# A change to a kernel

A Trainium2 kernel in raw Bass. Each change is traced through the code before it is run; then its result is given, and at the end why.

## The inputs

From the reference program:

~~~python
D_MODEL = 2048
BATCH = 1
SEQ = 256
DEPTH = 1
CHUNK = 64
Q_BLOCK = 128
MEM_LEN = 256
EPS = 1e-6
MIX_WIDTH = D_MODEL
ATTN_WIDTH = MIX_WIDTH // 2
DA_HEAD_DIM = 64
DA_HEADS = ATTN_WIDTH // (2 * DA_HEAD_DIM)
RNN_WIDTH = MIX_WIDTH - ATTN_WIDTH
RNN_BLOCKS = 8
RNN_BLOCK = RNN_WIDTH // RNN_BLOCKS
CONV_WIDTH = 4
RG_C = 8.0
X_HEADS = 4
X_HEAD_DIM = 128
X_WIDTH = X_HEADS * X_HEAD_DIM
D_FF = -(-8 * D_MODEL // (3 * 256)) * 256
IN_WIDTH = 3 * ATTN_WIDTH + 2 * RNN_WIDTH
NUM_BUCKETS = 32
MAX_DISTANCE = 1024
kernel_name = 'hybrid_diffattn_rglru_memxattn_layer'
~~~

The reference program's inputs, by name, type and shape:

~~~text
x: float32 [1, 256, 2048]
mem: float32 [1, 256, 2048]
rel_bias: float32 [32, 8]
attn_norm: float32 [1, 2048]
w_in: float32 [1, 2048, 5120]
da_q_norm: float32 [1, 64]
da_k_norm: float32 [1, 64]
da_lambda_q1: float32 [1, 64]
da_lambda_k1: float32 [1, 64]
da_lambda_q2: float32 [1, 64]
da_lambda_k2: float32 [1, 64]
da_subln: float32 [1, 128]
conv_w: float32 [1, 4, 1024]
conv_b: float32 [1, 1024]
gate_a_w: float32 [1, 8, 128, 128]
gate_a_b: float32 [1, 1024]
gate_x_w: float32 [1, 8, 128, 128]
gate_x_b: float32 [1, 1024]
rg_lambda: float32 [1, 1024]
rnn_out_norm: float32 [1, 1024]
w_out: float32 [1, 2048, 2048]
xattn_norm: float32 [1, 2048]
mem_norm: float32 [1, 2048]
xq_w: float32 [1, 2048, 512]
xk_w: float32 [1, 2048, 512]
xv_w: float32 [1, 2048, 512]
xq_norm: float32 [1, 128]
xk_norm: float32 [1, 128]
xo_w: float32 [1, 512, 2048]
ffn_norm: float32 [1, 2048]
w_gate_up: float32 [1, 2048, 11264]
w_down: float32 [1, 5632, 2048]
~~~

## The kernel

This version passes the check below. Parts that the changes do not touch are left out, as marked.

~~~python
from contextlib import ExitStack
import concourse.bass as bass
import concourse.mybir as mybir
import numpy as np
F32 = mybir.dt.float32
F32R = mybir.dt.float32r
BF16 = mybir.dt.bfloat16
ALU = mybir.AluOpType
ACT = mybir.ActivationFunctionType
AX = mybir.AxisListType.X
P = 128
D, S, M = 2048, 256, 256
TB = S // P
KD = D // P
AW, RW = 1024, 1024
RT = RW // P
H, DH = 8, 64
CONV = 4
RG_C = 8.0
XH, XD = 4, 128
# ... lines 21 to 29 left out
KT, NB = 2, 512
RING = 4
KC = KD // KT
G_Q, G_K, G_V, G_XR, G_YR, G_OA, G_OR, G_XK, G_XQ, G_XV, G_XO, G_GU = 0, 2, 4, 6, 8, 10, 14, 18, 19, 20, 21, 25
GROUPS = [("w_in", j * NB, 0, KD) for j in range(10)]
# ... lines 35 to 37 left out
GROUPS += [("xo_w", j * NB, 0, XH) for j in range(4)]
# ... lines 39 to 45 left out
FIRST = [_group.index(g) for g in range(len(GROUPS))]
LAST = [len(_group) - 1 - _group[::-1].index(g) for g in range(len(GROUPS))]
CEND = len(CHUNKS)
CGU, CDOWN = FIRST[G_GU], FIRST[G_DOWN]
PC = 2 * KC
# ... lines 51 to 56 stand in the diff
PV = [q + 9 for q in QK]
# ... lines 58 to 76 stand in the diff
_steps += [(c, ("tok", g, u)) for g, c in TOK.items() for u in range(2)]
_steps += [(c, ("at", h)) for h, c in enumerate(AT)]
# ... lines 79 to 81 left out
_steps += [(c, ("mem", j)) for j, c in enumerate(MT)]
_steps += [(CROSS, ("xp", h)) for h in range(XH)]
# ... lines 84 to 87 left out
LG = {("lam",): (1, 0), ("sumsq",): (0, 16)}
LG |= {("bias", h): (h % 2, h // 2 + h % 2) for h in range(H)}
LG |= {("qk", h, comp): (comp, 4 + comp + h) for h in range(H) for comp in range(2)}
LG |= {("gate", g): (g % 2, 12 + g // 2 + g % 2) for g in range(RT)}
LG |= {("xqk", h): (h % 2, 17 + h // 2) for h in range(XH)}
SS_ACT = ["x", "o0", "o1", "o2", "o3", "o4", "o5", "o6", "o7", "x2", "mem", "x3"]
SS_DVE = ["t0", "t1", "t2", "t3", f"t{G_XK}", f"t{G_XQ}"]
# ... lines 95 to 118 left out
C_AP, C_AN, C_SUB, C_QG, C_XQG, C_NLAM, C_EL, C_PROD, C_LAMS = 0, 8, 16, 17, 18, 19, 20, 22, 23
# ... lines 120 to 136 left out
def build(nc, A, out):
    scratch = nc.dram_tensor("bias_rows", (H * P * PITCH,), F32, kind="Internal").ap()
    with ExitStack() as ctx:
        def sb(name, shape, dt=F32, on=ctx):
            return on.enter_context(nc.sbuf_tensor(name, shape, dt))
        def sem(name):
            return ctx.enter_context(nc.semaphore(name))
        xres = sb("xres", [P, TB, D])
        xT_hi, xT_lo = sb("xT_hi", [P, KD, S], F32R), sb("xT_lo", [P, KD, S], F32R)
# ... lines 146 to 149 left out
        tok = sb("tok", [P, 2, TB, NB])
# ... lines 151 to 154 left out
        dcol = sb("dcol", [P, 80])
        ss, rs, ms, parts = sb("ss", [P, 106]), sb("rs", [P, 106]), sb("ms", [P, 106]), sb("parts", [P, 32])
        neghalf = sb("neghalf", [P, 16])
        sm = sb("sm", [P, 2, 20])
        with ExitStack() as early:
            xrT = sb("xrT", [P, RT, S + CONV - 1], on=early)
            xc, ga, gx = (sb(n, [P, RT, S], on=early) for n in ("xc", "ga", "gx"))
            assert RT * (4 * S + CONV - 1) <= 2 * KD * S + 64
        with ExitStack() as late:
            x2T_hi, x2T_lo = sb("x2T_hi", [P, KD, S], F32R, late), sb("x2T_lo", [P, KD, S], F32R, late)
# ... lines 165 to 167 left out
            yT = sb("yT", [P, RT, S], on=late)
# ... lines 169 to 173 left out
            kT, bias = sb("kT", [P, H, S], on=late), sb("bias", [P, H, S], on=late)
# ... lines 175 to 182 left out
            kmT, vm = sb("kmT", [P, XH, M], on=late), sb("vm", [P, TB, NB], on=late)
            qmT = kT[:, 0:XH, :]
            xp = yT[:, :, :].rearrange("p (h b) k -> p h b k", b=TB)
            xpT = qT[:, :, :].rearrange("p (h b) q -> p h b q", b=TB)
        with ExitStack() as ffn:
            hT_hi, hT_lo = sb("hT_hi", [P, KF, S], F32R, ffn), sb("hT_lo", [P, KF, S], F32R, ffn)
        acc = [ctx.enter_context(nc.psum_tensor(f"acc{i}", [P, NB], F32)) for i in range(4)]
        trp = [ctx.enter_context(nc.psum_tensor(f"trp{i}", [P, NB], F32)) for i in range(2)]
        lgp = [ctx.enter_context(nc.psum_tensor(f"lgp{i}", [P, NB], F32)) for i in range(2)]
        w_loaded = [sem(f"w_loaded{i}") for i in range(RING)]
        hi_ready, lo_ready, w_used = sem("hi_ready"), sem("lo_ready"), sem("w_used")
        acc_free = [sem(f"acc_free{i}") for i in range(2)]
        tr_done, tr_free = ([sem(f"{n}{i}") for i in range(2)] for n in ("tr_done", "tr_free"))
        lg_done, lg_free = ([sem(f"{n}{i}") for i in range(2)] for n in ("lg_done", "lg_free"))
# ... lines 197 to 201 left out
        relbb_ready, prod_ready, cols_ready = (
            sem(n) for n in ("relbb_ready", "prod_ready", "cols_ready"))
        spl_ready, dcol_ready = sem("spl_ready"), sem("dcol_ready")
        hi_x, hi_mem, hi_r, hi_o, hi_x2, hi_xo, hi_x3, hi_ff = (
            sem(f"hi_{n}") for n in ("x", "mem", "r", "o", "x2", "xo", "x3", "ff"))
        r_ready, xo_ready = sem("r_ready"), sem("xo_ready")
# ... lines 208 to 213 left out
        xmax, xweighed, xpv_done = (sem(n) for n in ("xmax", "xweighed", "xpv_done"))
# ... lines 215 to 223 left out
        def rscol(key, j=0):
            k = SCOL[key][0] + j
            return rs[:, k:k + 1]
        def o_place(u, b):
            return sg[:, b, u * 2 * P:(u + 1) * 2 * P] if u < 2 else on[:, u - 2, b, :]
        def banks(g):
            return acc[2 * (g % 2):2 * (g % 2) + 2]
        def free_after(g):
            return g // 2 + 1
        block = ctx.enter_context(nc.Block())
        @block.sync
        def _(sp):
# ... lines 236 to 239 left out
            def quarter(dst, name, j, loaded):
                sp.dma_start(dst[:, :, j * NB:(j + 1) * NB], blocks(A[name])[:, :, j * NB:(j + 1) * NB]).then_inc(loaded, 16)
# ... lines 242 to 273 left out
        def _(pool):
# ... lines 275 to 287 left out
            pool.memset(xrT[:, :, 0:CONV - 1], 0.0).then_inc(padded, 1)
# ... lines 289 to 321 left out
            for key in RS:
                if key == "t2":
                    pool.wait_ge(bias_out[0], 16 * H // 2)
                    pool.wait_ge(bias_out[1], 16 * H // 2)
                    moved = scratch[:].rearrange("(h m) -> h m", m=P * PITCH)[:, P - 1:P - 1 + P * (PITCH - 1)]\
                        .rearrange("h (p m) -> p h m", m=PITCH - 1)[:, :, 0:S]
                    pool.dma_start(bias[:, :, :], moved).then_inc(bias_in, 16)
                if key == "t3":
                    pool.wait_ge(bias_in, 16)
                    pool.memset(bias[0:64, :, S - 64:S], MASKED).then_inc(masked, 1)
                factors(key)
        @block.tensor
        def _(pe):
# ... lines 335 to 380 left out
            def before(c):
                g, t = CHUNKS[c]
                if c == FIRST[g] and g >= 2:
                    pe.wait_ge(acc_free[g % 2], g // 2)
                if g == G_Q:
                    tr_taken(("x", t // 2))
                if g == G_OA:
# ... lines 388 to 390 left out
                if g == G_XK:
                    tr_taken(("mem", t // 2))
# ... lines 393 to 399 stand in the diff
                w = GROUPS[g][0]
                if w == "w_out" and t < RT:
                    return oT_hi, oT_lo
                return (x2T_hi, x2T_lo) if w in ("xq_w", "xo_w") else (xT_hi, xT_lo)
            def steps(c):
# ... lines 405 to 410 left out
                if c in XT:
                    turn_res("x", XT.index(c))
                if c == LAMBDA:
                    pe.wait_ge(prod_ready, 1)
                    bank, done = lg_bank(("lam",))
# ... lines 416 to 422 stand in the diff
                    g = GATES.index(c)
                    pe.wait_ge(conv_done, g + 1)
                    pe.wait_ge(gates_in, 32)
                    bank, done = lg_bank(("gate", g))
                    pe.matmul(bank[:, 0:S], gaw[:, g, :], xc[:, g, :], start=True, stop=True)
                    pe.matmul(bank[:, S:2 * S], gxw[:, g, :], xc[:, g, :], start=True, stop=True).then_inc(done, 1)
                if c == SUMSQ:
                    pe.wait_ge(sq_ready, 2)
                    bank, done = lg_bank(("sumsq",))
                    for b, t in [(b, t) for b in range(TB) for t in range(RT)]:
# ... lines 433 to 435 left out
                for g, at in TOK.items():
                    if c == at:
                        if f"t{g}" not in SS_DVE:
                            pe.wait_ge(acc_free[g % 2], free_after(g))
# ... lines 440 to 466 left out
                if c in PV:
# ... lines 468 to 471 left out
                    pe.wait_ge(acc_free[g % 2], free_after(g))
# ... lines 473 to 477 left out
                if c in OT:
# ... lines 479 to 482 left out
                    for k in range(2):
                        for b in range(TB):
                            tr = pe.transpose(bank[:, (k * TB + b) * P:(k * TB + b + 1) * P],
                                              o_place(u, b)[:, k * P:(k + 1) * P], ident[:, :])
                    tr.then_inc(done, 1)
                if c in X2T:
                    g = G_OR + X2T[c]
                    pe.wait_ge(acc_free[g % 2], free_after(g))
                    turn_res("x2", 2 * X2T[c])
                    turn_res("x2", 2 * X2T[c] + 1)
                if c in MT:
                    turn_res("mem", MT.index(c))
                if c in X3T:
                    g = G_XO + X3T[c]
                    pe.wait_ge(acc_free[g % 2], free_after(g))
                    turn_res("x3", 2 * X3T[c])
# ... lines 499 to 508 stand in the diff
                bank, done = lg_bank(("xqk", h))
                for b in range(TB):
# ... lines 511 to 517 stand in the diff
                    for b in range(TB):
# ... lines 519 to 529 stand in the diff
            def chunk(c):
                g, t = CHUNKS[c]
                before(c)
# ... lines 533 to 535 left out
                group_chunk(hi, lo, [t, t + 1], c % RING, banks(g), c == FIRST[g], c == LAST[g]).then_inc(w_used, 1)
            for c in range(CGU):
                chunk(c)
                steps(c)
                if c == CROSS - 1:
                    cross_scores(0)
                    cross_scores(1)
                if c == CROSS:
                    cross()
            def turn_h(i):
                pe.wait_ge(acc_free[0], i + free_after(G_GU + 1))
# ... lines 547 to 554 left out
            def pair(i, peeled):
                for cc in range(PC):
                    if peeled:
                        before(CGU + cc)
                    if cc == 0 and not peeled:
                        pe.wait_ge(acc_free[1], i + (free_after(G_GU) - 1))
                    if cc == KC:
                        pe.wait_ge(acc_free[0], i + (free_after(G_GU + 1) - 1))
# ... lines 563 to 574 left out
            for c in range(CDOWN, CEND):
                g, t = CHUNKS[c]
                if t == 0 and g < G_DOWN + 2:
                    pe.wait_ge(acc_free[g % 2], g // 2)
# ... lines 579 to 593 left out
        def _(act):
# ... lines 595 to 597 left out
            act.activation(dcol[:, C_WARM:C_WARM + 1], ones[:, 0:1], ACT.Copy).then_inc(act_s, mine.one())
            def take(key):
                b, r = TR[key]
                act.wait_ge(tr_done[b], r + 1)
                return trp[b], tr_free[b]
            def take_lg(key):
                b, r = LG[key]
                act.wait_ge(lg_done[b], r + 1)
                return lgp[b], lg_free[b]
            def group_done(g):
                act.wait_ge(w_used, LAST[g] + 1)
            def gained(key, j, hi, gain, done):
                bank, _ = take((key, j))
                for k in range(2):
                    o = act.activation(hi[:, 2 * j + k, :], bank[:, k * S:(k + 1) * S], ACT.Copy, scale=col(gain, 2 * j + k))
                o.then_inc(done, 1)
            def squares(key, j):
# ... lines 615 to 617 left out
                for b in range(TB):
                    act.wait_ge(act_s, mine.n)
                    a = PCOL[key] + 2 * j + b
                    o = act.activation(sg[:, 0, :], src[:, b, j * NB:(j + 1) * NB], ACT.Square, accum_out=parts[:, a:a + 1])
                    if (j, b) == (3, TB - 1):
# ... lines 623 to 625 left out
            def to_tok(g, key):
                group_done(g)
                act.wait_ge(rs_ready, order(key, RS))
                before = [k for k in TOK if k < g and k % 2 == g % 2]
                if before:
                    for u in range(2):
                        b, r = TR[("tok", max(before), u)]
                        act.wait_ge(tr_done[b], r + 1)
                for b in range(TB):
                    o = act.activation(tok[:, g % 2, b, :], banks(g)[b][:, :], ACT.Copy, scale=rscol(key, b))
                o.then_inc(acc_free[g % 2], 1)
            def recurrent(c):
                for g in range(G_XR, G_OA):
                    if c == TOK[g] + 2:
                        for u in range(2):
                            bank, free = take(("tok", g, u))
                            f = g % 2 * 4 + 2 * u
                            dst = xrT[:, f:f + 2, CONV - 1:] if g < G_YR else yT[:, f:f + 2, :]
                            act.activation(dst, bank[:, :].rearrange("p (f t) -> p f t", f=2), ACT.Copy)\
                               .then_inc(free, 1)
                if c == QK[-1] + 2:
                    act.wait_ge(w_used, QK[-1] + 2)
                    act.dma_start(gaw[:, :, :], A["gate_a_w"][0].rearrange("g i j -> i g j")).then_inc(gates_in, 16)
                    act.dma_start(gxw[:, :, :], A["gate_x_w"][0].rearrange("g i j -> i g j")).then_inc(gates_in, 16)
                if c - 2 in GATES:
                    g = GATES.index(c - 2)
                    bank, free = take_lg(("gate", g))
                    act.activation(ga[:, g, :], bank[:, 0:S], ACT.Sigmoid, bias=col("gate_a_b", g))
                    act.activation(gx[:, g, :], bank[:, S:2 * S], ACT.Sigmoid, bias=col("gate_x_b", g)).then_inc(free, 1)
                for hf in range(2):
                    at = slice(4 * hf, 4 * hf + 4)
                    c0 = TOK[G_XR + hf] + 2
                    if c == c0 + 1:
                        for u in range(2):
                            b, r = TR[("tok", G_XR + hf, u)]
                            act.wait_ge(tr_free[b], r + 1)
                        act.wait_ge(padded, 1)
                    if c0 + 1 <= c < c0 + 5:
                        f = 4 * hf + c - c0 - 1
                        act.activation(xc[:, f, :], xrT[:, f, CONV - 1:], ACT.Identity, bias=col("conv_b", f),
                                       scale=col("conv_w", (CONV - 1) * RT + f)).then_inc(conv0, 1)
# ... lines 667 to 676 left out
                    if c == c0 + 13:
                        act.wait_ge(var, hf + 1)
                        act.activation(gx[:, at, :], xrT[:, at, 0:S], ACT.Sqrt).then_inc(root, 1)
                    if c == GELU[hf]:
# ... lines 681 to 683 left out
                        act.activation(yT[:, at, :], yT[:, at, :], ACT.Gelu_apprx_tanh).then_inc(gelu_done, 1)
                if c == SUMSQ + 1:
                    bank, free = take_lg(("sumsq",))
                    a = SCOL["r"][0]
                    act.activation(ss[:, a:a + TB], bank[:, 0:TB], ACT.Copy).then_inc(free, 1)
                if c in R_OUT:
                    j = R_OUT.index(c)
                    act.wait_ge(sq_ready, j + 1)
                    for f in range(4 * j, 4 * j + 4):
                        act.activation(xT_hi[:, RT + f, :], yT[:, f, :], ACT.Copy, scale=col("rnn_out_norm", f)).then_inc(hi_r, 1)
            def heads(c):
                if c - 3 in QK:
# ... lines 696 to 701 left out
                    for comp in range(2):
                        for n, at in ((0, slice(0, P)), (1, slice(P, P + S))):
                            i = 2 * comp + n
                            o = act.activation(pr[:, comp, at], lg[:, comp, at], ACT.Exp, bias=s[:, 4 + i:5 + i],
                                               accum_out=s[:, 8 + i:9 + i])
                    o.then_inc(exped, 1)
                if c - 2 in AT:
                    h = AT.index(c - 2)
                    bank, free = take(("at", h))
# ... lines 711 to 713 left out
                    act.activation(aT[:, h % 2, :], bank[:, 0:384], ACT.Copy).then_inc(free, 1)
                if c - 2 in PV:
                    h = PV.index(c - 2)
                    bank, _ = take(("pv", h))
                    a = SCOL[f"o{h}"][0]
                    for b in range(TB):
                        o = act.activation(o_place(h // 2, b)[:, h % 2 * P:(h % 2 + 1) * P], bank[:, b * P:(b + 1) * P], ACT.Square,
                                           accum_out=ss[:, a + b:a + b + 1])
                    o.then_inc(ss_act, 1)
                if c - 3 in PV:
                    h = PV.index(c - 3)
                    act.wait_ge(rs_ready, order(f"o{h}", RS))
                    bank, free = take(("pv", h))
                    for b in range(TB):
                        o = act.activation(o_place(h // 2, b)[:, h % 2 * P:(h % 2 + 1) * P], bank[:, b * P:(b + 1) * P], ACT.Copy,
                                           scale=rscol(f"o{h}", b))
                    o.then_inc(free, 1)
                if c - 2 in OT:
                    u = OT.index(c - 2)
                    bank, _ = take(("o", u))
                    act.wait_ge(w_used, QK[-1] + 2)
                    act.wait_ge(scored, H)
                    act.activation(oT_hi[:, 2 * u:2 * u + 2, :], bank[:, :].rearrange("p (f t) -> p f t", f=2), ACT.Copy,
                                   scale=dc(C_SUB)).then_inc(hi_o, 1)
            def heads_of_qk(c):
                for g in range(G_Q, G_V):
                    if c == TOK[g] + 2:
                        for u in range(2):
                            bank, free = take(("tok", g, u))
                            f = g % 2 * 4 + 2 * u
# ... lines 744 to 766 stand in the diff
                    act.wait_ge(cols_ready, 1)
                    act.activation(dcol[:, C_ABS:C_ABS + 8], cols[:, VEC["rg_lambda"]:VEC["rg_lambda"] + 8], ACT.Abs)\
                       .then_inc(act_s, mine.one())
                    act.wait_ge(act_s, mine.n)
                    act.activation(dcol[:, C_E:C_E + 8], dcol[:, C_ABS:C_ABS + 8], ACT.Exp, scale=-1.0)\
                       .then_inc(spl_ready, 1)
                if c == LAMBDA + 1:
                    bank, free = take_lg(("lam",))
                    act.activation(dcol[:, C_EL:C_EL + 2], bank[:, 0:2], ACT.Exp).then_inc(free, 1)
                if c in X_SQ:
                    j = X_SQ.index(c)
                    act.wait_ge(x_in[j], 16)
                    squares("x", j)
                if MEM_SQ <= c < MEM_SQ + 4:
# ... lines 781 to 787 stand in the diff
                    if c == LAST[g] + 3:
                        act.wait_ge(ss_dve, len(SS_DVE))
                        act.wait_ge(acc_free[g % 2], free_after(g))
                        squares("x3", g - G_XO)
                if c - 2 in BIAS_ROWS:
                    h = BIAS_ROWS.index(c - 2)
                    bank, free = take_lg(("bias", h))
                    if h >= 2:
                        act.wait_ge(bias_out[h % 2], 16 * (h // 2))
                    act.activation(bias_row[h % 2][:, 0:REL + 1], bank[:, 0:REL + 1], ACT.Copy).then_inc(free, 1)
                if c - 3 in BIAS_ROWS:
                    h = BIAS_ROWS.index(c - 3)
                    b, r = LG[("bias", h)]
                    act.wait_ge(lg_free[b], r + 1)
# ... lines 802 to 808 stand in the diff
                        group_done(g)
                        for b in range(TB):
                            o = act.activation(v[:, b, (g - G_V) * NB:(g - G_V + 1) * NB], banks(g)[b][:, :], ACT.Copy,
                                               scale=rscol("x", b))
                        o.then_inc(acc_free[g % 2], 1)
# ... lines 814 to 821 stand in the diff
                        act.activation(qmT[:, 2 * u:2 * u + 2, :], bank[:, :].rearrange("p (f t) -> p f t", f=2), ACT.Copy,
                                       scale=dc(C_XQG)).then_inc(free, 1)
                if c == TOK[G_XK] + 2:
                    for u in range(2):
                        bank, free = take(("tok", G_XK, u))
# ... lines 827 to 833 stand in the diff
                    if c == at + 1:
                        gained("x3", 2 * j, xT_hi, "ffn_norm", hi_x3)
                        gained("x3", 2 * j + 1, xT_hi, "ffn_norm", hi_x3)
            for c in range(CGU):
# ... lines 838 to 840 left out
                act.activation(w_hi[:, c % RING], raw[:, c % RING], ACT.Copy).then_inc(hi_ready, 1)
                if c < KC:
                    if c == 0:
                        b, r = TR[("gain",)]
# ... lines 845 to 850 stand in the diff
                for u in range(2):
                    act.wait_ge(tr_done[u], i + (TR_FF[u] + 1))
                    t = (PAIRS - 1) * 4 + 2 * u if last else i * 4 + 2 * u
                    dst = hT_hi[:, t:t + 2, :] if last else hT_hi[:, bass.ds(t, 2), :]
                    act.activation(dst, trp[u][:, :].rearrange("p (f t) -> p f t", f=2), ACT.Copy).then_inc(hi_ff, 1)
            def pair(i, peeled):
                for cc in range(PC):
                    act.wait_ge(w_loaded[cc % RING], i * (16 * PC // RING) + 16 * ((CGU + cc) // RING + 1))
                    act.wait_ge(w_used, i * PC + (CGU + cc - RING + 1))
                    act.activation(w_hi[:, cc % RING], raw[:, cc % RING], ACT.Copy).then_inc(hi_ready, 1)
# ... lines 861 to 864 left out
                    if cc == KC + 1:
# ... lines 866 to 868 left out
                        else:
                            act.wait_ge(acc_free[0], i + (free_after(G_GU + 1) - 1))
                        for b in range(TB):
                            o = act.activation(sg[:, b, :], banks(G_GU)[b][:, :], ACT.Silu, scale=rscol("x3", b))
                        o.then_inc(acc_free[1], 1)
# ... lines 874 to 881 left out
            for c in range(CDOWN, CEND):
                act.wait_ge(w_loaded[c % RING], 16 * (c // RING + 1))
                act.wait_ge(w_used, c - RING + 1)
                act.activation(w_hi[:, c % RING], raw[:, c % RING], ACT.Copy).then_inc(hi_ready, 1)
# ... lines 886 to 894 left out
        def _(dve):
            mine = Count()
            def take(key):
                b, r = TR[key]
                dve.wait_ge(tr_done[b], r + 1)
                return trp[b], tr_free[b]
            def gained_lo(key, j, hi, lo, gain, hi_done):
                b, r = TR[(key, j)]
                dve.wait_ge(hi_done, j + 1)
                for k in range(2):
                    t = 2 * j + k
                    o = dve.scalar_tensor_tensor(out=lo[:, t, :], in0=trp[b][:, k * S:(k + 1) * S], scalar=col(gain, t),
                                                 in1=hi[:, t, :].bitcast(F32), op0=ALU.mult, op1=ALU.subtract)
                o.then_inc(tr_free[b], 1)
            def norm_sums(g, n):
                dve.wait_ge(acc_free[g % 2], free_after(g))
                key = f"t{g}"
                a, width, _ = SCOL[key]
                dve.tensor_tensor(sg[:, :, :], tok[:, g % 2], tok[:, g % 2], ALU.mult).then_inc(dve_s, mine.one())
# ... lines 914 to 916 left out
            def norm(g, n):
# ... lines 918 to 920 left out
                t = tok[:, g % 2].rearrange("p b (h n) -> p (b h) n", n=n)
                dve.tensor_tensor(t, t, rs[:, a:a + width].unsqueeze(2).broadcast_to([P, width, n]), ALU.mult)\
                   .then_inc(tok_normed, 1)
            def gains():
                bank, free = take(("gain",))
                dve.tensor_copy(cols0[:, :], bank[:, 0:NV0]).then_inc(free, 1)
                b, r = TR[("gain",)]
                dve.wait_ge(free, r + 1)
            def setup():
                dve.wait_ge(const_ready, 1)
                bank, free = take(("vec",))
                dve.tensor_copy(cols[:, :], bank[:, 0:NV1 + NV2]).then_inc(free, 1)
                b, r = TR[("vec",)]
                dve.wait_ge(free, r + 1)
                dve.tensor_tensor(dc(C_PROD), cols[:, V_L1:V_L1 + 1], cols[:, V_L2:V_L2 + 1], ALU.mult)\
                   .then_inc(cols_ready, 1)
                dve.wait_ge(cols_ready, 1)
                dve.tensor_scalar(pbc[:, :], ones[:, :], dc(C_PROD), None, ALU.mult).then_inc(prod_ready, 1)
# ... lines 939 to 951 stand in the diff
                dve.reciprocal(d(C_Z), d(C_R)).then_inc(dve_s, mine.one())
                dve.wait_ge(dve_s, mine.n)
                dve.tensor_tensor(d(C_R), d(C_Z), d(C_E), ALU.mult).then_inc(dve_s, mine.one())
                dve.wait_ge(dve_s, mine.n)
# ... lines 956 to 961 stand in the diff
                                             op0=ALU.add, op1=ALU.mult).then_inc(dve_s, mine.one())
                dve.tensor_scalar(d(C_SP), cols[:, VEC["rg_lambda"]:VEC["rg_lambda"] + 8], -1.0, 0.0, ALU.mult, ALU.max)\
# ... lines 964 to 970 left out
                b, r = LG[("lam",)]
                dve.wait_ge(lg_free[b], r + 1)
                dve.tensor_tensor(dc(C_LAMS), dc(C_EL + 1), dc(C_EL), ALU.subtract).then_inc(dve_s, mine.one())
                dve.wait_ge(dve_s, mine.n)
                dve.tensor_scalar(dc(C_NLAM), dc(C_LAMS), -LAMBDA_INIT, None, ALU.add).then_inc(dcol_ready, 1)
            def recurrent(c):
                for hf in range(2):
# ... lines 978 to 995 left out
                    if c == c0 + 12:
                        dve.wait_ge(decay, hf + 1)
                        dve.tensor_tensor(xrT[:, at, 0:S], ga[:, at, :], ga[:, at, :], ALU.mult).then_inc(dve_s, mine.one())
# ... lines 999 to 1008 left out
                    if c == GELU[hf] + 1:
                        dve.wait_ge(scanned, hf + 1)
                        dve.wait_ge(gelu_done, hf + 1)
                        dve.tensor_tensor(yT[:, at, :], yT[:, at, :], xrT[:, at, 0:S], ALU.mult).then_inc(dve_s, mine.one())
                        dve.wait_ge(dve_s, mine.n)
                        dve.tensor_tensor(xc[:, at, :], yT[:, at, :], yT[:, at, :], ALU.mult).then_inc(sq_ready, 1)
# ... lines 1015 to 1022 left out
            def heads(c):
                if c - 2 in QK:
# ... lines 1025 to 1032 left out
                    for comp in range(2):
                        b, r = LG[("qk", h, comp)]
                        dve.wait_ge(lg_done[b], r + 1)
# ... lines 1036 to 1043 left out
                if c - 4 in QK:
# ... lines 1045 to 1050 left out
                    at = (slice(0, P), slice(P, P + S))
# ... lines 1052 to 1059 left out
                if c - 2 in OT:
                    u = OT.index(c - 2)
                    b, r = TR[("o", u)]
                    dve.wait_ge(hi_o, u + 1)
                    dve.scalar_tensor_tensor(out=oT_lo[:, 2 * u:2 * u + 2, :],
# ... lines 1065 to 1084 stand in the diff
                dve.wait_ge(lg_free[b], r + 1)
                dve.reciprocal(s[:, 4:6], s[:, 2:4]).then_inc(dve_s, mine.one())
                dve.wait_ge(dve_s, mine.n)
# ... lines 1088 to 1095 stand in the diff
                if g == G_OR:
                    dve.wait_ge(rs_ready, order("r", RS))
                for b in range(TB):
                    cols_j = xres[:, b, j:j + NB]
                    if G_OR <= g < G_XO:
                        o = dve.scalar_tensor_tensor(out=cols_j, in0=banks(g)[b][:, :], scalar=rscol("r", b), in1=cols_j,
                                                     op0=ALU.mult, op1=ALU.add)
                    else:
                        o = dve.tensor_tensor(cols_j, banks(g)[b][:, :], cols_j, ALU.add)
                o.then_inc(acc_free[g % 2], 1)
# ... lines 1106 to 1113 stand in the diff
                    n = DH if g < G_V else XD
                    if c == LAST[g] + (2 if g == G_XQ else 3):
                        if g == G_Q:
                            dve.wait_ge(ss_act, order("x", SS_ACT))
                        if g == G_XK:
                            dve.wait_ge(ss_act, order("mem", SS_ACT))
# ... lines 1120 to 1132 stand in the diff
                    if c == at + 1:
                        gained_lo("x3", 2 * j, xT_hi, xT_lo, "ffn_norm", hi_x3)
                        gained_lo("x3", 2 * j + 1, xT_hi, xT_lo, "ffn_norm", hi_x3)
            def low(slot):
                dve.tensor_tensor(w_lo[:, slot], raw[:, slot], w_hi[:, slot].bitcast(F32), ALU.subtract)\
                   .then_inc(lo_ready, 1)
            gains()
            for c in range(CGU):
                dve.wait_ge(hi_ready, c + 1)
                low(c % RING)
# ... lines 1143 to 1148 stand in the diff
                dve.wait_ge(w_used, i * PC + (CGU + PC))
                dve.wait_ge(acc_free[1], i + free_after(G_GU))
                for b in range(TB):
                    o = dve.scalar_tensor_tensor(out=tok[:, 0, b, :], in0=banks(G_GU + 1)[b][:, :], scalar=rscol("x3", b),
                                                 in1=sg[:, b, :], op0=ALU.mult, op1=ALU.mult)
                o.then_inc(acc_free[0], 1)
            def hidden_lo(i, last=False):
                for u in range(2):
# ... lines 1157 to 1159 left out
                    dve.tensor_tensor(hT_lo[:, at, :], trp[u][:, :].rearrange("p (f t) -> p f t", f=2),
                                      hT_hi[:, at, :].bitcast(F32), ALU.subtract).then_inc(tr_free[u], 1)
# ... lines 1162 to 1174 left out
            def add_out(g):
                dve.wait_ge(w_used, LAST[g] + 1)
# ... lines 1177 to 1211 left out
~~~

## The check

Each version is built for the chip and then run in the instruction-level simulator with its race detector on. The run must end, and the outputs must be finite and agree with the reference within bounds. A version can fail by a data race, a semaphore race, a deadlock, NaN or inf, wrong values, a read of memory that it has not written, or a refusal by the build. The simulator fills memory that was never written with NaN and refuses most reads of bytes that still belong to an earlier tile.

## Change 1, to the kernel above

~~~diff
--- before.py
+++ after.py
@@ -51,6 +51,7 @@
 assert CGU % RING == 0 and CDOWN % RING == 0 and PC % RING == 0
 VECS = 8
 LAMBDA = 10
+MORE = 23
 BIAS_ROWS = [12 + h for h in range(H)]
 QK = [32 + 4 * h for h in range(H)]
 AT = [q + 5 for q in QK]
@@ -58,19 +59,18 @@
 OT = [QK[-1] + 3 + 4 * u for u in range(4)]
 XT = [-1, -1, 0, 1, 2, 3, 4, 5]
 TOK = {g: LAST[g] + 6 for g in range(G_Q, G_V)}
-TOK |= {g: LAST[g] + 3 for g in range(G_XR, G_OA)}
-TOK[G_OA - 1] = LAST[G_OA - 1] + 2
+TOK |= {g: LAST[g] + 4 for g in range(G_XR, G_OA)}
 TOK[G_XK], TOK[G_XQ] = LAST[G_XK] + 6, LAST[G_XQ] + 5
 GATES = [TOK[G_XR + f // 4] + 5 + f % 4 for f in range(RT)]
-GELU = [LAST[G_YR + 1] + 1, LAST[G_YR + 1] + 4]
+GELU = [TOK[G_YR] + 3, TOK[G_YR + 1] + 3]
 SUMSQ = GELU[1] + 2
-R_OUT = [GELU[0] + 3, SUMSQ + 2]
+R_OUT = [GELU[0] + 5, SUMSQ + 2]
 X2T = {LAST[G_OR + j] + 3: j for j in range(4)}
 X3T = {LAST[G_XO + j] + 3: j for j in range(4)}
 MT = [FIRST[G_XK] - d for d in (8, 7, 5, 4)] + [FIRST[G_XK] - 1 + d for d in (0, 1, 2, 4)]
 X_SQ = [1, 3, 5, 7]
 MEM_LOAD = FIRST[G_XK] - 14
-MEM_SQ = FIRST[G_XK] + 4
+MEM_SQ = FIRST[G_XK] + 5
 CROSS = LAST[G_XV]
 _steps = [(-1, ("gain",)), (VECS, ("vec",))]
 _steps += [(c, ("x", j)) for j, c in enumerate(XT)]
@@ -393,7 +393,7 @@
                 if g == G_XQ:
                     tr_taken(("x2", t // 2))
                 if g == G_XO:
-                    pe.wait_ge(xo_ready, 2)
+                    pe.wait_ge(xo_ready, t // 2 + 1)
                 if g == G_GU:
                     tr_taken(("x3", t // 2))
             def stationary(g, t):
@@ -416,7 +416,7 @@
                     pe.matmul(bank[:, 0:2], pbc[:, :], sel[:, :], start=True, stop=True).then_inc(done, 1)
                 if c in BIAS_ROWS:
                     h = BIAS_ROWS.index(c)
-                    pe.wait_ge(relbb_ready, 1)
+                    pe.wait_ge(relbb_ready, h // 4 + 1)
                     bank, done = lg_bank(("bias", h))
                     pe.matmul(bank[:, 0:REL + 1], rel_bb[:, h, :], onehot[:, :], start=True, stop=True).then_inc(done, 1)
                 if c in GATES:
@@ -499,10 +499,13 @@
                     turn_res("x3", 2 * X3T[c] + 1)
             def cross():
                 cross_scores(2)
-                cross_out(0)
+                cross_turn(0)
                 cross_scores(3)
-                for h in range(1, XH):
+                cross_turn(1)
+                for h in range(XH):
                     cross_out(h)
+                    if h + 2 < XH:
+                        cross_turn(h + 2)
             def cross_scores(h):
                 for key in (("tok", G_XK, h // 2), ("tok", G_XQ, h // 2)):
                     tr_taken(key)
@@ -511,7 +514,7 @@
                     mm = pe.matmul(bank[:, b * M:(b + 1) * M], qmT[:, h, b * P:(b + 1) * P], kmT[:, h, :],
                                    start=True, stop=True)
                 mm.then_inc(done, 1)
-            def cross_out(h):
+            def cross_turn(h):
                 pe.wait_ge(xweighed, h + 1)
                 bank, done = tr_bank(("xp", h))
                 for kb in range(2):
@@ -519,11 +522,11 @@
                         tr = pe.transpose(bank[:, kb * S + b * P:kb * S + (b + 1) * P],
                                           xp[:, h, b, kb * P:(kb + 1) * P], ident[:, :])
                 tr.then_inc(done, 1)
+            def cross_out(h):
                 if h == 0:
-                    pe.wait_ge(acc_free[G_XQ % 2], free_after(G_XQ))
                     pe.wait_ge(acc_free[G_XV % 2], free_after(G_XV))
                 tr_taken(("xp", h))
-                o_ps = acc[2 + h // 2][:, h % 2 * S:(h % 2 + 1) * S]
+                o_ps = banks(G_XV)[h // 2][:, h % 2 * S:(h % 2 + 1) * S]
                 pe.matmul(o_ps, vm[:, 0, h * P:(h + 1) * P], xpT[:, h, 0, :], start=True, stop=False)
                 pe.matmul(o_ps, vm[:, 1, h * P:(h + 1) * P], xpT[:, h, 1, :], start=False, stop=True)\
                   .then_inc(xpv_done, 1)
@@ -744,23 +747,30 @@
                             q = g < G_K
                             act.activation((qT if q else kT)[:, f:f + 2, :], bank[:, :].rearrange("p (f t) -> p f t", f=2),
                                            ACT.Copy, scale=dc(C_QG) if q else cols[:, V_KN:V_KN + 1]).then_inc(free, 1)
+            def cross_exp(h):
+                bank, free = take_lg(("xqk", h))
+                act.wait_ge(xmax, h + 1)
+                s = sm[:, h % 2, :]
+                for b in range(TB):
+                    o = act.activation(xp[:, h, b, :], bank[:, b * M:(b + 1) * M], ACT.Exp, bias=s[:, b:b + 1],
+                                       accum_out=s[:, 2 + b:3 + b])
+                o.then_inc(free, 1)
+            def cross_taken(h):
+                bank, free = take(("xp", h))
+                act.activation(xpT[:, h], bank[:, :].rearrange("p (b q) -> p b q", b=2), ACT.Copy).then_inc(free, 1)
             def cross():
-                for h in range(XH):
-                    if h == 2:
-                        group_done(G_XV)
-                        for b in range(TB):
-                            o = act.activation(vm[:, b, :], banks(G_XV)[b][:, :], ACT.Copy, scale=rscol("mem", b))
-                        o.then_inc(acc_free[G_XV % 2], 1)
-                    bank, free = take_lg(("xqk", h))
-                    act.wait_ge(xmax, h + 1)
-                    s = sm[:, h % 2, :]
-                    for b in range(TB):
-                        o = act.activation(xp[:, h, b, :], bank[:, b * M:(b + 1) * M], ACT.Exp, bias=s[:, b:b + 1],
-                                           accum_out=s[:, 2 + b:3 + b])
-                    o.then_inc(free, 1)
+                group_done(G_XV)
+                for b in range(TB):
+                    o = act.activation(vm[:, b, :], banks(G_XV)[b][:, :], ACT.Copy, scale=rscol("mem", b))
+                o.then_inc(acc_free[G_XV % 2], 1)
+                for h in range(2):
+                    cross_exp(h + 2)
+                    cross_taken(h)
+                cross_taken(2)
+                cross_taken(3)
                 for u in range(2):
                     act.wait_ge(xpv_done, 2 * u + 2)
-                    act.activation(x2T_hi[:, 2 * u:2 * u + 2, :], acc[2 + u][:, :].rearrange("p (f t) -> p f t", f=2),
+                    act.activation(x2T_hi[:, 2 * u:2 * u + 2, :], banks(G_XV)[u][:, :].rearrange("p (f t) -> p f t", f=2),
                                    ACT.Copy).then_inc(hi_xo, 1)
             def steps(c):
                 if c == VECS + 1:
@@ -781,7 +791,7 @@
                     act.wait_ge(mem_in[c - MEM_SQ], 16)
                     squares("mem", c - MEM_SQ)
                 for g in range(G_OR, G_OR + 4):
-                    if c == LAST[g] + 3:
+                    if c == LAST[g] + 4:
                         act.wait_ge(acc_free[g % 2], free_after(g))
                         squares("x2", g - G_OR)
                 for g in range(G_XO, G_XO + 4):
@@ -802,7 +812,7 @@
                     act.dma_start(scratch[h * P * PITCH:(h + 1) * P * PITCH].rearrange("(p m) -> p m", m=PITCH),
                                   bias_row[h % 2][:, 0:PITCH]).then_inc(bias_out[h % 2], 16)
                 for g in TOK:
-                    if c == LAST[g] + (1 if g in (G_OA - 1, G_XQ) else 2):
+                    if c == LAST[g] + (1 if g == G_XQ else 3 if G_XR <= g < G_OA else 2):
                         to_tok(g, {G_XK: "mem", G_XQ: "x2"}.get(g, "x"))
                 for g in (G_V, G_V + 1):
                     if c == LAST[g] + 2:
@@ -814,8 +824,8 @@
                 heads_of_qk(c)
                 heads(c)
                 recurrent(c)
-                if c - 1 in MT:
-                    gained("mem", MT.index(c - 1), xT_hi, "mem_norm", hi_mem)
+                if c - 2 in MT:
+                    gained("mem", MT.index(c - 2), xT_hi, "mem_norm", hi_mem)
                 if c == TOK[G_XQ] + 1:
                     for u in range(2):
                         bank, free = take(("tok", G_XQ, u))
@@ -827,7 +837,7 @@
                         act.activation(kmT[:, 2 * u:2 * u + 2, :], bank[:, :].rearrange("p (f t) -> p f t", f=2), ACT.Copy,
                                        scale=col("xk_norm")).then_inc(free, 1)
                 for at, j in X2T.items():
-                    if c == at + 1:
+                    if c == at + 2:
                         gained("x2", 2 * j, x2T_hi, "xattn_norm", hi_x2)
                         gained("x2", 2 * j + 1, x2T_hi, "xattn_norm", hi_x2)
                 for at, j in X3T.items():
@@ -845,6 +855,9 @@
                         act.wait_ge(tr_free[b], r + 1)
                     gained("x", c, xT_hi, "attn_norm", hi_x)
                 steps(c)
+                if c == CROSS + 2:
+                    cross_exp(0)
+                    cross_exp(1)
                 if c == CROSS + 3:
                     cross()
             def hidden_hi(i, last=False):
@@ -939,13 +952,14 @@
                 dve.tensor_scalar(dc(C_SUB), col("da_subln"), 1.0 - LAMBDA_INIT, None, ALU.mult)
                 dve.tensor_scalar(dc(C_QG), cols[:, V_QN:V_QN + 1], DH ** -0.5, None, ALU.mult)
                 dve.tensor_scalar(dc(C_XQG), col("xq_norm"), XD ** -0.5, None, ALU.mult)
+            def widen(h0):
                 dve.wait_ge(small_in, 32)
-                for h in range(H):
+                for h in range(h0, h0 + 4):
                     o = dve.tensor_scalar(rel_bb[:, h, :], ones[0:NBUCK, :], rel_b[:, h:h + 1], None, ALU.mult)
                 o.then_inc(relbb_ready, 1)
+            def d(k):
+                return dcol[:, k:k + 8]
             def more_columns():
-                def d(k):
-                    return dcol[:, k:k + 8]
                 dve.wait_ge(spl_ready, 1)
                 dve.tensor_scalar(d(C_R), d(C_E), 2.0, None, ALU.add).then_inc(dve_s, mine.one())
                 dve.wait_ge(dve_s, mine.n)
@@ -956,6 +970,7 @@
                 dve.tensor_tensor(d(C_Z2), d(C_R), d(C_R), ALU.mult).then_inc(dve_s, mine.one())
                 dve.wait_ge(dve_s, mine.n)
                 dve.tensor_scalar(d(C_LOG), d(C_Z2), 1.0 / 17, None, ALU.mult).then_inc(dve_s, mine.one())
+            def last_columns():
                 for n in (15, 13, 11, 9, 7, 5, 3, 1):
                     dve.wait_ge(dve_s, mine.n)
                     dve.scalar_tensor_tensor(out=d(C_LOG), in0=d(C_LOG), scalar=1.0 / n, in1=d(C_Z2 if n > 1 else C_R),
@@ -1065,20 +1080,11 @@
                                              in0=trp[b][:, :].rearrange("p (f t) -> p f t", f=2), scalar=dc(C_SUB),
                                              in1=oT_hi[:, 2 * u:2 * u + 2, :].bitcast(F32), op0=ALU.mult, op1=ALU.subtract)\
                        .then_inc(tr_free[b], 1)
-            def cross():
-                for h in range(XH):
-                    b, r = LG[("xqk", h)]
-                    s = sm[:, h % 2, :]
-                    dve.wait_ge(lg_done[b], r + 1)
-                    dve.tensor_reduce(s[:, 0:2], lgp[b][:, :].rearrange("p (b k) -> p b k", b=TB), AX, ALU.max, negate=True)\
-                       .then_inc(xmax, 1)
-                    if h:
-                        cross_weights(h - 1)
-                cross_weights(XH - 1)
-                for u in range(2):
-                    dve.wait_ge(hi_xo, u + 1)
-                    dve.tensor_tensor(x2T_lo[:, 2 * u:2 * u + 2, :], acc[2 + u][:, :].rearrange("p (f t) -> p f t", f=2),
-                                      x2T_hi[:, 2 * u:2 * u + 2, :].bitcast(F32), ALU.subtract).then_inc(xo_ready, 1)
+            def cross_max(h):
+                b, r = LG[("xqk", h)]
+                dve.wait_ge(lg_done[b], r + 1)
+                dve.tensor_reduce(sm[:, h % 2, 0:2], lgp[b][:, :].rearrange("p (b k) -> p b k", b=TB), AX, ALU.max, negate=True)\
+                   .then_inc(xmax, 1)
             def cross_weights(h):
                 b, r = LG[("xqk", h)]
                 s = sm[:, h % 2, :]
@@ -1088,8 +1094,17 @@
                 for n in range(TB):
                     o = dve.tensor_scalar(xp[:, h, n, :], xp[:, h, n, :], s[:, 4 + n:5 + n], None, ALU.mult)
                 o.then_inc(xweighed, 1)
-                bank, free = take(("xp", h))
-                dve.tensor_copy(xpT[:, h], bank[:, :].rearrange("p (b q) -> p b q", b=2)).then_inc(free, 1)
+            def cross():
+                for h in range(2):
+                    cross_weights(h)
+                for h in range(2, XH):
+                    cross_max(h)
+                for h in range(2, XH):
+                    cross_weights(h)
+                for u in range(2):
+                    dve.wait_ge(hi_xo, u + 1)
+                    dve.tensor_tensor(x2T_lo[:, 2 * u:2 * u + 2, :], banks(G_XV)[u][:, :].rearrange("p (f t) -> p f t", f=2),
+                                      x2T_hi[:, 2 * u:2 * u + 2, :].bitcast(F32), ALU.subtract).then_inc(xo_ready, 1)
             def residual(g):
                 j = (g - (G_OA if g < G_OR else G_OR if g < G_XO else G_XO)) * NB
                 dve.wait_ge(w_used, LAST[g] + 1)
@@ -1106,8 +1121,12 @@
             def steps(c):
                 if c == VECS + 1:
                     setup()
-                if c == LAMBDA + 2:
+                if c in (BIAS_ROWS[0] - 2, BIAS_ROWS[2] - 1):
+                    widen(0 if c < BIAS_ROWS[0] else 4)
+                if c == MORE:
                     more_columns()
+                if c == MORE + 1:
+                    last_columns()
                 recurrent(c)
                 heads(c)
                 for g in (0, 1, 2, 3, G_XK, G_XQ):
@@ -1120,13 +1139,13 @@
                         norm_sums(g, n)
                     if c == LAST[g] + (4 if g == G_XQ else 5):
                         norm(g, n)
-                if c - 1 in MT:
-                    gained_lo("mem", MT.index(c - 1), xT_hi, xT_lo, "mem_norm", hi_mem)
+                if c - 2 in MT:
+                    gained_lo("mem", MT.index(c - 2), xT_hi, xT_lo, "mem_norm", hi_mem)
                 for g in list(range(G_OA, G_OR + 4)) + list(range(G_XO, G_XO + 4)):
-                    if c == LAST[g] + 2:
+                    if c == LAST[g] + (3 if g < G_XO else 2):
                         residual(g)
                 for at, j in X2T.items():
-                    if c == at + 1:
+                    if c == at + 2:
                         gained_lo("x2", 2 * j, x2T_hi, x2T_lo, "xattn_norm", hi_x2)
                         gained_lo("x2", 2 * j + 1, x2T_hi, x2T_lo, "xattn_norm", hi_x2)
                 for at, j in X3T.items():
@@ -1143,6 +1162,9 @@
                 if c < KC:
                     gained_lo("x", c, xT_hi, xT_lo, "attn_norm", hi_x)
                 steps(c)
+                if c == CROSS + 2:
+                    cross_max(0)
+                    cross_max(1)
                 if c == CROSS + 3:
                     cross()
             def hidden(i):
~~~

### Trace

1. The diff, in order.
- Constants: `MORE = 23`; `TOK` for the xr and yr groups becomes `LAST[g] + 4`; `GELU`, `R_OUT` and `MEM_SQ` move. These drive the use of `trp`, `xrT` and `yT`.
- PE `before`: `xo_ready` is awaited per half. The bias rows wait `relbb_ready` at `h // 4 + 1`.
- PE cross: split into `cross_turn` and `cross_out`; the output moves from `acc[2:4]` to `banks(G_XV)`; the `G_XQ` wait is dropped.
- ACT cross: `cross_exp`, `cross_taken`, `vm` first, `xpT` now copied here.
- ACT steps: x2 squares at +4, `to_tok` of groups 6..9 at +3, mem and x2 gains two steps after the transpose.
- DVE: `widen`, `more_columns`/`last_columns`, `cross_max`, cross order, residual at +3, low-part gains at +2.

2. Chunk numbers. `KD/KT` is 8, so each w_in group has 8 chunks and, in group order, `LAST[6..9]` = 55, 63, 71, 79. Lines 39 to 45 are left out, but the printed schedule (`QK` from 32, gates ranked after the last `qk` on each `lgp`) fits this order. TOK was 58, 66, 74, 81 and is now 59, 67, 75, 83. `QK[-1]` = 60. `OT` = 63, 67, 71, 75. `AT` ends at 65 and `PV` at 69.

3. Do any transposes now meet at one step? At 59, AT has 57 and 61 and PV has 57 and 61, so none. At 67, `("tok", 7, 0)`, `("tok", 7, 1)` and `("o", 1)` meet. At 75, `("tok", 8, 0)`, `("tok", 8, 1)` and `("o", 3)` meet. The old values 58, 66, 74, 81 met no `OT`. There are only two banks, `trp0` and `trp1`.

4. PE order within step 67: `for g, at in TOK.items()` stands before `if c in OT`. The two tok transposes fill both banks, then `o` needs one of them again. The body of `tr_bank` and the building of `TR` are left out. Two facts remain: three keys share two banks, and the bank's old contents must be freed before the overwrite. With banks alternating, `o` takes the bank of `("tok", 7, 0)` and waits on its `tr_free`.

5. Who frees `("tok", 7, 0)`? Only ACT `recurrent(c)` does, at `c == TOK[g] + 2`, which is 69: `take(("tok", g, u))`, then the copy into `xrT` with `.then_inc(free, 1)`. Nothing on DVE frees a tok bank.

6. What does ACT do before that at c = 69? The printed context is `heads_of_qk(c)`, `heads(c)`, `recurrent(c)`. `heads_of_qk` covers groups 0..3 only. In `heads(69)`, `if c - 2 in OT` holds with 67, u = 1, so `take(("o", u))` issues `act.wait_ge(tr_done[b], r + 1)`. That count comes from the `o` transposes, which PE has not issued. ACT's stream stops ahead of `recurrent(69)`.

7. The cycle: PE at step 67 waits for `tr_free` of the tok bank; its increment lies in ACT `recurrent(69)`; ACT stands in `heads(69)` waiting for `tr_done` of `("o", 1)`; PE would raise that only after its wait. Can ACT reach 69 at all? Its slot wait is `w_used` at 69 - 4 + 1 = 66, met since chunk 67 was issued before the PE steps. DVE's low part of 67 precedes its own `o` work at 69. So both sides arrive.

8. Test against the older case of three in a step: `TOK[3]` = 31 + 6 = 37 and `AT[0]` = 37. At 39 ACT runs `heads_of_qk` first, which frees the tok banks, then `heads` takes `("at", 0)`. That order resolves. For groups 6..9 the freeing call comes after `heads`, so the same count of transposes does not resolve. Before the change the tok banks of 66 were freed at ACT step 68, one step before `heads(69)`.

9. Could the omitted key order rescue it? If `TR` ranked `o` before tok while PE issues tok first, the counts would contradict the code. If `tr_bank` had no free wait, the overwrite would be a race, yet `tr_free` and `tr_taken` exist for this and `gained_lo` increments them with each use. The cycle is the reading that fits.

10. Column work: `widen(0)` at 10 and `widen(4)` at 13 raise `relbb_ready` to 1 and 2. Rows 12..15 need 1 and 16..19 need 2. `setup` at 9 comes before both. `last_columns` at 24 ends well before the first head's use after 32. `d` is now defined in the outer scope. This closes.

11. Cross banks: `G_XV` = 20 gives `acc[0:2]`. The output there waits `acc_free[0] >= 11`, raised after the `vm` copies. `G_XO` = 21 writes `acc[2:4]` behind `acc_free[1] >= 10`, so the dropped `G_XQ` wait is covered. Group 22 writes `acc[0:2]`, but group 21 at t = 2 waits `xo_ready >= 2`, after both DVE reads. Two heads share a bank: the Trainium skill's PSUM page says `first_mm` clears bits, not data, and head 0 is already complete, so its columns stay.

12. Cross order: PE `scores(2)` needs `xqk` 0 freed by ACT at 137, whose slot wait is 134 uses, already done. `cross_exp(2)` waits `xmax >= 3`, which DVE raises after `cross_weights(0)` and `(1)`; `sm[:, 0, 2:4]` has been read by then. `cross_turn(2)` reuses the bank freed by `cross_taken(0)`. No cycle is found.

13. Mem and x2 turns: X2T = 102, 106, 110, 114 and MT = 104, 105, 107, 108, 111, 112, 113, 115. At 106, x2 needs mem of 104 and 105, freed at 106 and 107, and is itself taken at 108. At 114 it needs those freed at 114 and 115, and is taken at 116. These close.

14. Other recurrent moves: `GELU` is 78 and 86, after the yT copies at 77 and 85. `SUMSQ` 88 follows `sq_ready` 2 at 87. `R_OUT[0]` = 83 writes `xT_hi` after the slot wait of 80 uses, so w_in is finished. These close.

15. Weighing: the cycle at PE 67 / ACT 69 depends on program order, so every schedule meets it, well before the cross part. The remaining doubt is the unseen `TR` and `tr_bank` lines. The forecast is a deadlock between PE and ACT over a transpose bank.

Verdict before the run: it deadlocks (chance of passing: 9 in 100).

### Result

The version deadlocked.

~~~text
DeadlockException: Deadlock detected!
simulate(): machine quiescent with 27 timeline(s) still parked — deadlock:
  core 0 I-205: parked on SemWait { wait: SyncWait { sync_type: semaphore, id: 106, ant_name: Some("w_used"), wait_mode: sem_ge_imm, wait_value: Some(69), wait_reg: None }, receive_overhead_ns: 0 }
  core 0 I-2076: parked on SemWait { wait: SyncWait { sync_type: semaphore, id: 111, ant_name: Some("tr_free0"), wait_mode: sem_ge_imm, wait_value: Some(19), wait_reg: None }, receive_overhead_ns: 29 }
  core 0 I-5752: parked on SemWait { wait: SyncWait { sync_type: semaphore, id: 109, ant_name: Some("tr_done0"), wait_mode: sem_ge_imm, wait_value: Some(20), wait_reg: None }, receive_overhead_ns: 4 }
  core 0 I-7151: parked on SemWait { wait: SyncWait { sync_type: semaphore, id: 144, ant_name: Some("hi_o"), wait_mode: sem_ge_imm, wait_value: Some(2), wait_reg: None }, receive_overhead_ns: 7 }
  core 0 I-754: parked on SemWait { wait: SyncWait { sync_type: semaphore, id: 151, ant_name: Some("ss_act"), wait_mode: sem_ge_imm, wait_value: Some(9), wait_reg: None }, receive_overhead_ns: 35 }
[cut]
~~~

## Trying a fix

Step 7 found this cycle at PE 67 and ACT 69: PE waits `tr_free0` for 19, ACT `tr_done0` for 20, DVE `hi_o` for 2. `TOK[7] = 67` set it off; `TOK[8] = 75` repeats it with `("o", 3)`. ACT must free the tok bank before `heads(c)`.

~~~diff
--- before.py
+++ after.py
@@ -823,6 +823,6 @@
                         o.then_inc(acc_free[g % 2], 1)
                 heads_of_qk(c)
+                recurrent(c)
                 heads(c)
-                recurrent(c)
                 if c - 2 in MT:
                     gained("mem", MT.index(c - 2), xT_hi, "mem_norm", hi_mem)
~~~

ACT at 69 and 77 now copies both tok transposes and raises their `tr_free` before it takes `o`, so PE can issue `("o", 1)` and `("o", 3)`. At those steps the gate matmuls come ahead of the tok transposes on PE, so `take_lg` is met too. DVE already runs `recurrent` before `heads`. The risks are a left-out wait in ACT's `recurrent` that leaned on the old order, and a hidden fault in the later mem, x2 or cross parts. Chance of passing: 77 in 100.

The patched version passed the check.

The run confirms that no wait in ACT's `recurrent` leans on `heads` of the same step; the patched version was not run on a chip. The patch cures the cycle at 67 and at 75 and keeps the whole change. It moves more than the cycle needs: only the tok copies had to come first, yet the gate and convolution work of a step now also precedes ACT's head work. That head work gives up its chance to go ahead of `recurrent`'s waits. The printed code shows no further place to mend.

## Why change 1 failed

The rule comes from the code: a stream runs in order, so it may wait only for increments that are already made or that can be reached without passing that wait. Before the change, the tok turns of 66 and 74 were freed at ACT steps 68 and 76, one step before `heads` took the `o` turns of 67 and 75. On a chip the kernel would hang too (not run): the Trainium skill's page on debugging hangs lists unsatisfiable semaphore waits as a cause.

The trace in hindsight. Steps 3, 4, 6 and 7 decided it, and they hold: the meeting at 67, PE's tok-before-o order, and ACT's `heads` before `recurrent` at 69. Step 2 rested on left-out lines for the chunk order; `w_used` 69 agrees with it. Steps 4 and 9 inferred the free wait in `tr_bank` and the bank alternation; the message shows that the wait exists and fits the bank named. The chunk numbers in steps 12 and 13 also rest on the left-out group list. The trace named no second fault. The changes closed in steps 10 to 14 stand unaltered in the patched version, so its pass supports those closings in the simulator, though no run tested them one by one.

To carry over. When a schedule constant moves a transpose into a step that already has another on the same two banks, compare the producer's order of keys in that step with the order in which the consumer's stream frees and takes them.
